# A change to a kernel

A Trainium2 kernel in raw Bass. Each change is traced through the code before it is run; then its result is given, and at the end why.

## The inputs

From the reference program:

~~~python
D_MODEL = 1024
BATCH = 1
SEQ = 256
DEPTH = 1
D_MIX = D_MODEL
SC_WIDTH = D_MIX // 4
SC_GROUPS = 4
SC_KERNEL = 3
GDN_WIDTH = D_MIX // 2
GDN_HEADS = 4
GDN_HEAD_DIM = GDN_WIDTH // GDN_HEADS
GDN_CONV = 4
GDN_CHUNK = 64
SB_WIDTH = D_MIX - SC_WIDTH - GDN_WIDTH
SB_HEADS = 4
SB_HEAD_DIM = SB_WIDTH // SB_HEADS
SB_BLOCK = 128
D_FF = 256 * ((8 * D_MODEL // 3 + 255) // 256)
FFN_CONV = 3
NORM_EPS = 1e-6
SPLIT_SIZES = (SC_WIDTH, SC_WIDTH, SC_WIDTH,
               GDN_WIDTH, GDN_WIDTH, GDN_WIDTH, GDN_WIDTH, GDN_HEADS, GDN_HEADS,
               SB_WIDTH, SB_WIDTH, SB_WIDTH)
D_IN_PROJ = 3 * SC_WIDTH + 4 * GDN_WIDTH + 2 * GDN_HEADS + 3 * SB_WIDTH
HEAD_DIM = 64
N_DIFF_HEADS = D_MODEL // 256
DIFF_WIDTH = N_DIFF_HEADS * 2 * HEAD_DIM
N_NAT_HEADS = D_MODEL // 128
NAT_WIDTH = N_NAT_HEADS * HEAD_DIM
MIX_WIDTH = DIFF_WIDTH + NAT_WIDTH
GRID_W = 64
NAT_KH_MAX = 8
NAT_KW = 16
Q_BLOCK = 128
N_EXPERTS = 32
TOP_K = 4
D_FF_EXPERT = D_MODEL
MOE_BLOCK = 128
def setup_inputs(seed=0):
    out = dict(first_inputs(seed))
    for name, value in second_inputs(seed + 1).items():
        if name != "x":
            out[name + "_2"] = value
    return out
def setup_inputs(seed=0):
    import zlib
    import numpy as np
    out = dict(_drawn_inputs(seed))
    spreads = {}
    factors = {'g_post_mix_2': 2.681,
     'lam_k2_2': 8.0,
     'g_subln_2': 2.942,
     'nat_rpb_2': 5.052,
     'g_post_ffn_2': 8.0,
     'b1_2': 8.0,
     'b2_2': 8.0}
    for name, (base, spread) in spreads.items():
        noise = np.random.default_rng([zlib.crc32(name.encode()), seed]).standard_normal(out[name].shape)
        drawn = base * np.exp(spread * noise) if base else spread * noise
        out[name] = __import__('jax').numpy.asarray(drawn.astype(out[name].dtype))
    for name, factor in factors.items():
        out[name] = (out[name] * factor).astype(out[name].dtype)
    return out
~~~

## The kernel

This version passes the check below. Parts that the changes do not touch are left out, as marked.

~~~python
from contextlib import ExitStack
import numpy as np
import concourse.bass as bass
from concourse import mybir
F32 = mybir.dt.float32
I32 = mybir.dt.int32
BF16 = mybir.dt.bfloat16
F32R = mybir.dt.float32r
ALU = mybir.AluOpType
ACT = mybir.ActivationFunctionType
AX_X = mybir.AxisListType.X
P = 128
D = 1024
L = 256
# ... lines 15 to 21 left out
NE = 32
TOPK = 4
CAP = 32
# ... lines 25 to 38 left out
NPMAX = 64
CO, _at = {}, 0
for _n, _w in (("ident", P), ("ones", P), ("slot", P), ("before", P), ("count", NPMAX),
# ... lines 42 to 54 left out
def first_block_and_moe(nc, consts, vecs, stream, bada, rows, natb, w1, w2, b1, b2, x, out):
    ctx = ExitStack()
    with ctx:
# ... lines 58 to 62 left out
        flat = ctx.enter_context(nc.psum_tensor("acc", [P, 8 * 512], F32))
        sems = {}
        def S(name):
            if name not in sems:
                sems[name] = ctx.enter_context(nc.semaphore(name))
            return sems[name]
# ... lines 69 to 91 left out
        def bank(b, n=1):
# ... lines 93 to 114 left out
        ident, ones, before, after = const("ident"), const("ones"), const("before"), const("after")
# ... lines 116 to 200 left out
        RM, PMT, GTT = temp(NPMAX), temp(256), temp(256)
        MAXPASS = L // CAP
# ... lines 203 to 207 left out
        AT, YS, GS, XG = temp(256), temp(256), temp(256), three(temp(256), 2)
        SG, SGT = three(temp(256), T), temp(256)
        PP, GP = three(temp(T * NPMAX), T), three(temp(T * NPMAX), T)
        OH, OHB = at(A8_AT, NPMAX), at(A8_AT + NPMAX, CAP // 2).bitcast(BF16)
        SEL = three(at(A8_AT + NPMAX + CAP // 2, T * CAP), T)
        passes = ctx.enter_context(nc.sbuf_tensor("passes", [1, 72 + 2 * NE], I32))
        H2R = XN
        LP, STACK, GATE4 = XN[:, 0, 0:256], AT[:, 0:NE], three(GS, T)
# ... lines 216 to 247 left out
        def _(sp):
# ... lines 249 to 309 left out
            def expert_in_turn(i, n):
                return sp.value_load(passes[0:1, bass.ds(72 + ESTEP * i + n // 6, 1)], min_val=0, max_val=NE - 1)
            def last_pass(i, n):
                return sp.value_load(passes[0:1, bass.ds(72 + NE + ESTEP * i + n // 6, 1)], min_val=0, max_val=NPMAX - 1)
# ... lines 314 to 338 left out
        def pe_norm(i):
            pe = nc.tensor
            pe.wait_ge(S("xn"), T * i)
            for k in range(KC):
                for t in range(T):
                    o = 512 * (k // 2) + 256 * (k % 2) + 128 * t
                    last = nc.tensor.transpose(flat[:, o:o + 128], XN[:, t, 128 * k:128 * k + 128], ident)
# ... lines 346 to 373 left out
        def split_columns(i, slot, hi, regions, norm=None, past_up=None):
            first = [len(regions) == 2 or j % 2 == 0 for j in range(len(regions))]
# ... lines 376 to 382 left out
            for j, (o, cols, t) in enumerate(regions):
                for k in range(KC):
                    if norm is not None and j == 0 and k % 2 == 0:
                        nc.tensor.wait_ge(S("x_split"), 4 * (norm - 1) + (X_ORDER if norm == 3 else IN_ORDER)[k // 2] + 1)
                    one(o, cols, t, wh, xh, start=(k == 0 and first[j]), stop=False, skip_group_check=True)
# ... lines 388 to 396 left out
        def in_regions(j):
            made = []
            for g in (2 * j, 2 * j + 1):
                a0 = 256 * (g % 2)
                for c in range(2):
                    o = flat[:, 512 * (g % 4) + 256 * c:512 * (g % 4) + 256 * c + 256]
                    if g in (8, 9, 10):
                        made.append((o, slice(a0, a0 + 256), c))
                    else:
                        made.append((o, slice(a0 + 128 * c, a0 + 128 * c + 128), None))
            return made
# ... lines 408 to 444 left out
        def _(pe):
            mm = nc.tensor.matmul
            def keep_busy(b, n, width):
                for _ in range(n):
                    mm(flat[:, 512 * b:512 * b + width], ident, at(CST, width), start=True, stop=True)
# ... lines 450 to 489 left out
            for m in range(M8):
                t, h = divmod(m, NH)
                last = nc.tensor.transpose(flat[:, 3072 + 128 * m:3072 + 128 * m + 128],
                                           KT[:, L * h + P * t:L * h + P * t + P], ident)
# ... lines 494 to 496 left out
            for m in range(M8):
                for b in range(2):
                    r, c = tile(b, m)
                    last = mm(flat[r, 2048 + GCH * m:2048 + GCH * m + GCH], XIT[r, c], ident[r, r], start=True, stop=True)
# ... lines 501 to 544 left out
            for m in range(M8):
                t, h = divmod(m, NH)
                last = nc.tensor.transpose(flat[:, 3072 + 128 * m:3072 + 128 * m + 128],
                                           VT[:, L * h + P * t:L * h + P * t + P], ident)
# ... lines 549 to 667 left out
            def turn_gated(t):
                pe.wait_ge(S("og"), t + 1)
                for h in range(NH):
                    last = nc.tensor.transpose(flat[:, 1024 + 512 * t + 128 * h:1024 + 512 * t + 128 * h + 128],
                                               OG[:, 512 * t + 128 * h:512 * t + 128 * h + 128], ident)
# ... lines 673 to 682 left out
            def picks(g, b):
                for k in range(4):
                    last = mm(flat[:, 512 * b + 4 * k:512 * b + 4 * k + 4], MODR[g][:, 128 * k:128 * k + 128], ident[:, 0:128:32],
                              start=True, stop=True)
                return last
            def gate_rows(i, b):
                for h in range(2):
                    q = 2 * i + h
                    last = mm(bank(b + h), ident[:, 32 * q:32 * q + 1].broadcast_to([P, P]), MODR[1 + i], start=True, stop=True)
# ... lines 692 to 789 left out
            def in2_regions(j):
                made = []
                for g in (2 * j, 2 * j + 1):
                    b, a0 = 4 + g % 3, 256 * (g % 2)
                    if j in (2, 5):
                        made.append((g, bank(b), slice(0, 512), g % 2, True, True))
                    else:
                        made += [(g, flat[:, 512 * b + 256 * c:512 * b + 256 * c + 256], slice(a0 + 128 * c, a0 + 128 * c + 128),
                                  None, c == 0, c == 1) for c in range(2)]
                return made
# ... lines 800 to 842 left out
            def turn(v):
# ... lines 844 to 846 left out
                for kt in range(T):
                    for qt in range(T):
                        o = 1024 + 512 * (v % 2) + 256 * kt + 128 * qt
                        last = nc.tensor.transpose(flat[:, o:o + 128],
                                                   PA[v % 2][:, 256 * qt + 128 * kt:256 * qt + 128 * kt + 128], ident)
# ... lines 852 to 862 left out
            def diff_turned():
                pe.wait_ge(*step("d_scaled"))
                for v in range(NH):
                    for qt in range(T):
                        o = (3584, 2048)[v // 2] + 256 * (v % 2) + 128 * qt
                        last = nc.tensor.transpose(flat[:, o:o + 128], DO[:, 256 * v + 128 * qt:256 * v + 128 * qt + 128], ident)
# ... lines 869 to 965 left out
            for k in range(4):
                nc.tensor.transpose(flat[:, 128 * k:128 * k + 128], HT[:, k, 0:128], ident)
# ... lines 968 to 972 left out
            for k in range(4, KC):
                last = nc.tensor.transpose(flat[:, 128 * k:128 * k + 128], HT[:, k, 0:128], ident)
# ... lines 975 to 979 left out
            mm(flat[:, 3104:3136], ones, MASK[:, 0, :], start=False, stop=True)
            for t in range(T):
                mm(flat[0:32, 3136:3137], MASK[:, t, :], ones[:, 0:1], start=(t == 0), stop=(t == T - 1))
            for t in range(T):
                last = mm(flat[0:32, 3137:3137 + NE], ones[:, 0:32], MASK[:, t, :], start=(t == 0), stop=(t == T - 1))
            last.then_inc(*signal("pos"))
            for k in range(KC):
                last = nc.tensor.transpose(flat[:, 1024 + 128 * k:1024 + 128 * k + 128], HT[:, k, 128:256], ident)
            last.then_inc(S("h2r"), 1)
            pe.wait_ge(*step("cnr"))
            mm(flat[0:32, 2560:2592], POS[0:32].broadcast_to([32, 32]), ident[0:32, 0:32], start=True, stop=True)
            mm(flat[0:32, 2592:2624], CNR[0:32].broadcast_to([32, 32]), ident[0:32, 0:32], start=True, stop=True)\
              .then_inc(*signal("posrow"))
            pe.wait_ge(S("gate"), 2)
            for t in range(T):
                o = 3584 + 128 * t
                nc.tensor.transpose(flat[0:32, o:o + 128], PM[:, t, :], ident)
                last = mm(flat[:, o + 256:o + 384], GATE4[:, t, :], ident, start=True, stop=True)
            last.then_inc(*signal("pmt"))
            pe.wait_ge(*step("perm"))
            mm(flat[0:1, 2624:2656], CCE[0:32], PERM[0:32], start=True, stop=True)
            mm(flat[0:1, 2656:2688], CNR[0:32], PERM[0:32], start=True, stop=True)
            mm(flat[0:1, 2688:2720], const("rank")[0:32, NE + 1:NE + 2], PERM[0:32], start=True, stop=True)
            mm(flat[0:1, 2720:2721], CNR[0:32], ones[0:32, 0:1], start=True, stop=True).then_inc(*signal("cum"))
            pe.wait_ge(*step("pmt_in"))
            pe.wait_ge(S("oh"), 2)
            for t in range(T):
                o = 2048 + NPMAX * t
                mm(flat[:, o:o + NPMAX], PMT[0:32, 128 * t:128 * t + 128], OH[0:32], start=True, stop=False)
                last = mm(flat[:, o:o + NPMAX], ones[0:32, :], RM[0:32], start=False, stop=True)
            last.then_inc(*signal("pp"))
            for t in range(T):
                o = 3584 + NPMAX * t
                last = mm(flat[:, o:o + NPMAX], GTT[0:32, 128 * t:128 * t + 128], OH[0:32], start=True, stop=True)
            last.then_inc(*signal("gp"))
            def gather():
                for t in range(T):
                    for q in range(4):
                        last = mm(flat[32 * q:32 * q + 32, 3072:3328], SEL[:, t, :], H2R[:, t, 256 * q:256 * q + 256],
                                  start=(t == 0), stop=(t == T - 1))
                last.then_inc(S("g"), 1)
            def gather_transpose():
                for b in range(2):
                    last = nc.tensor.transpose(flat[:, 3584 + 128 * b:3584 + 128 * b + 128], GS[:, 128 * b:128 * b + 128], ident)
                last.then_inc(S("h"), 1)
            def scatter(turn, signal):
                for q, t in ((0, turn), (2, turn), (1, 1 - turn), (3, 1 - turn)):
                    r = slice(32 * q, 32 * q + 32)
                    o = 1024 * t + 256 * q
                    last = mm(flat[:, o:o + 256], SGT[r, 128 * t:128 * t + 128], YS[r, :], start=False, stop=False,
                              skip_group_check=True)
                last.then_inc(S(signal), 1)
            def up1(loaded):
                for kk in range(4):
                    wp = loaded(kk)
                    for b in range(2):
                        for q in range(4):
                            last = mm(flat[32 * q:32 * q + 32, 2048:2560], XG[:, b, 32 * kk:32 * kk + 32],
                                      wp[:, 2048 * b + 512 * q:2048 * b + 512 * q + 512],
                                      start=(kk == 0 and b == 0), stop=(kk == 3 and b == 1))
                        if kk == 0 and b == 0:
                            for q in range(4):
                                mm(flat[32 * q:32 * q + 32, 2048:2560], OHB[0:3 * NE, :], B1P[0:3 * NE, 512 * q:512 * q + 512],
                                   start=False, stop=False)
                    if kk < 3:
                        last.then_inc(S("wused"), 1)
                last.then_inc(S("w1"), 1)
            def down1(loaded):
                for c in range(KC):
# ... lines 1049 to 1055 stand in the diff
                    if c == 3:
                        last.then_inc(S("w2_half"), 1)
                last.then_inc(S("w2"), 1)
            def up_pass(p, loaded):
                pe.wait_ge(S("xg"), p + 1)
                pe.wait_ge(S("ohb"), p + 1)
# ... lines 1062 to 1086 stand in the diff
            pe.wait_ge(S("g_in"), 1)
            gather_transpose()
            pe.wait_ge(S("b_in"), 64)
            for q in range(4):
                t, h = divmod(q, 2)
                r = slice(32 * q, 32 * q + 32)
                mm(bank(q), GTT[r, 128 * t:128 * t + 128], B2[r, 512 * h:512 * h + 512], start=True, stop=False, skip_group_check=True)\
                  .then_inc(S("b2_in"), 1)
            pe.wait_ge(S("b1_parts"), B1PARTS)
            pe.wait_ge(*step("cum_in"))
            for j in range(NE):
                def loaded(r):
                    n = 6 * j + r
                    s = n % NSLOT
                    pe.wait_ge(S(f"slot{s}_loaded"), 16 * (slot_base[s] + n // NSLOT + 1))
                    return slot_of(n)
                first = pe.value_load(passes[0:1, j:j + 1], min_val=0, max_val=NPMAX - 1)
                turns = pe.value_load(passes[0:1, j + NE:j + NE + 1], min_val=1, max_val=L // CAP)
# ... lines 1105 to 1111 stand in the diff
                n[0] += 1
                ins.then_inc(S(name), 1)
                eng.wait_ge(S(name), n[0])
            return link
        def table_of(func, to=1):
            nc.scalar.activation(warm[:, to:to + 1], warm[:, 0:1], func)
        def act_square(i):
            a = nc.scalar
            for t in range(1 if i == 1 else T):
                if i == 1:
                    a.wait_ge(S("x0_in"), 16)
                else:
                    a.wait_ge(S(f"x{i}"), t + 1)
                a.activation(XN[:, t, :], X[:, t, :], ACT.Square, accum_out=ssq[:, t:t + 1]).then_inc(S("ssq"), 1)
        def act_rstd(i):
            a = nc.scalar
            act_square(i)
            a.wait_ge(S("rinv"), NORMS.index(i) + 1)
            a.activation(rstd, mean, ACT.Sqrt).then_inc(S("rstd"), 1)
            a.wait_ge(S("vec_in"), 16)
        def act_x_hi(i, scale):
            a = nc.scalar
            act_rstd(i)
            for b in range(4):
                a.wait_ge(S("xT"), 4 * (i - 1) + b + 1)
                for k in (2 * b, 2 * b + 1):
                    last = a.activation(XHI[:, k, :], flat[:, 256 * k:256 * k + 256], ACT.Copy, scale=scale[:, k:k + 1])
                last.then_inc(S("x_hi"), 1)
        def act_norm(i, scale, shift):
            a = nc.scalar
            act_rstd(i)
            for b in (1, 3):
                a.wait_ge(S("xT"), 4 * (i - 1) + b + 1)
                for k in (2 * b, 2 * b + 1):
                    last = a.activation(HT[:, k, :], flat[:, 256 * k:256 * k + 256], ACT.Identity,
                                        bias=shift[:, k:k + 1], scale=scale[:, k:k + 1])
                last.then_inc(S("hT_act"), 1)
        def w_hi(eng, i):
            n = SPLIT[i]
            slot = piece(eng, n)
            if i >= 2:
                eng.wait_ge(S("hi_used"), i - 1)
                eng.wait_ge(S("lo_ready"), i - 1)
            if eng is nc.vector:
                eng.tensor_copy(HI[i % 2], slot).then_inc(S("hi_dve"), 1)
            else:
                eng.activation(HI[i % 2], slot, ACT.Copy).then_inc(S("hi_act"), 1)
        def w_lo(i):
            v, s = nc.vector, SPLIT[i] % NSLOT1
            wait_hi(v, i)
            v.tensor_tensor(LO[s], ring[:, s, :], HI[i % 2].bitcast(F32), ALU.subtract).then_inc(S("lo_ready"), 1)
        def rows_hi(n, dst, signal):
            a = nc.scalar
            a.activation(dst, piece(a, n), ACT.Copy).then_inc(S(signal), 1)
        def rows_lo(n, hi, ready, turn, signal):
            v, s = nc.vector, n % NSLOT1
            v.wait_ge(S(ready), turn)
            v.tensor_tensor(LO[s], ring[:, s, :], hi.bitcast(F32), ALU.subtract).then_inc(S(signal), 1)
        def dve_rstd(link, i):
            v = nc.vector
            v.wait_ge(S("ssq"), SQUARES[i])
            link(v.tensor_scalar(mean, ssq[:, 0:2], 1.0 / D, EPS, ALU.mult, ALU.add))
            v.reciprocal(mean, mean).then_inc(S("rinv"), 1)
            v.wait_ge(S("rstd"), NORMS.index(i) + 1)
            for t in range(T):
                v.tensor_scalar(XN[:, t, :], X[:, t, :], rstd[:, t:t + 1], None, ALU.mult).then_inc(S("xn"), 1)
        def dve_x_lo(i, scale):
            v = nc.vector
            for b in range(4):
# ... lines 1181 to 1204 left out
        def _(a):
# ... lines 1206 to 1210 left out
            f(three(HI[0], KC)[:, :, 256:512], three(piece(a, SPLIT[0]), KC)[:, :, 256:512], ACT.Copy).then_inc(S("hi0_act"), 1)
            w_hi(a, 1)
            a.wait_ge(*step("ab"))
            f(AB[0:16], flat[0:16, 2048:2304], ACT.Copy).then_inc(*signal("ab_in"))
# ... lines 1215 to 1221 left out
            def first_tap(j):
                dst = (KT, VT, QT)[j]
                for pp in range(2):
                    g = 2 * j + pp
                    a.wait_ge(S("proj"), g + 1)
                    for c in range(2):
                        ch = 2 * pp + c
                        last = f(dst[:, L * ch:L * ch + L], flat[:, 512 * (g % 4) + 256 * c:512 * (g % 4) + 256 * c + 256],
                                 ACT.Copy, scale=gconv[:, 4 * j + ch, 3:4])
                    last.then_inc(S("gconv_first"), 1)
            def copied(g, dst, func=ACT.Copy, scale=1.0):
# ... lines 1233 to 1251 left out
            for m in range(M8):
                f(KD[:, 128 * m:128 * m + 128], flat[:, 3072 + 128 * m:3072 + 128 * m + 128], ACT.Copy, scale=KDS[:, m:m + 1])
            for m in range(M8):
                last = f(VK[:, 256 * m + 128:256 * m + 256], flat[:, 3072 + 128 * m:3072 + 128 * m + 128], ACT.Copy, scale=EGC[:, m:m + 1])
# ... lines 1256 to 1259 left out
            f(XI, bank(4), ACT.Copy).then_inc(*signal("xi_in"))
# ... lines 1261 to 1263 left out
            def evacuate_y(l):
                a.wait_ge(S("y"), l)
                f(YL, bank(4), ACT.Copy).then_inc(S("yl"), 1)
# ... lines 1267 to 1275 left out
            for m in range(M8):
                last = f(VK[:, 256 * m:256 * m + 128], flat[:, 3072 + 128 * m:3072 + 128 * m + 128], ACT.Copy, scale=KNORM[:, m:m + 1])
# ... lines 1278 to 1290 left out
            f(three(U, M8), flat[:, 2048:4096].rearrange("p (m c) -> p m c", m=M8)[:, :, 0:128], ACT.Copy)
            f(three(NW, M8), flat[:, 2048:4096].rearrange("p (m c) -> p m c", m=M8)[:, :, 128:256], ACT.Copy, scale=-1.0)\
# ... lines 1293 to 1297 left out
            f(S1, bank(4), ACT.Copy).then_inc(*signal("s1"))
# ... lines 1299 to 1301 left out
            f(S2, bank(6), ACT.Copy).then_inc(*signal("s2_in"))
# ... lines 1303 to 1310 left out
            f(S3, bank(6), ACT.Copy).then_inc(*signal("s3_in"))
# ... lines 1312 to 1324 left out
            for t in range(T):
                a.wait_ge(S("y_turned"), t + 1)
                f(MO_YHI[:, 0:4, 128 * t:128 * t + 128], three(bank(2 + t), NH), ACT.Copy, scale=vec("gnorm")).then_inc(S("y_gdn_hi"), 1)
# ... lines 1328 to 1336 left out
            for hp in range(2):
                a.wait_ge(S("sb_o"), hp + 1)
                f(MO_YHI[:, 6 + hp, :], flat[:, 2048 + 512 * hp:2048 + 512 * hp + 256], ACT.Copy).then_inc(S("sb_y"), 1)
# ... lines 1340 to 1344 left out
            for j in range(PUP):
# ... lines 1346 to 1350 left out
                for c in range(4):
                    last = f(uc[:, 256 * c:256 * c + 256], flat[:, o + 256 * c:o + 256 * c + 256], ACT.Copy,
# ... lines 1353 to 1367 left out
            def projected(g):
                a.wait_ge(S("proj2"), g + 1)
                dst = (DQ, DK, DV, NQ, NK, NV)[g // 2][:, 512 * (g % 2):512 * (g % 2) + 512]
                f(dst, bank(4 + g % 3), ACT.Copy, scale=0.125 if g // 2 in (0, 3) else 1.0).then_inc(S("proj2_in"), 1)
# ... lines 1372 to 1378 left out
            def evac(v):
# ... lines 1380 to 1384 left out
                f(PT[v % 2], bank(2 + v % 2), ACT.Copy).then_inc(S("pt"), 1)
            def diff_o(v):
                a.wait_ge(S("ov"), v + 1)
                o = 3584 + 256 * (v % 2)
                f(DO[:, 256 * v:256 * v + 256], flat[:, o:o + 256], ACT.Copy)
# ... lines 1390 to 1393 left out
            def nat_y(p):
# ... lines 1395 to 1398 left out
                f(OUT_YHI[:, 4 + p, :], flat[:, o:o + 256], ACT.Copy)
                f(YN[p % 2], flat[:, o:o + 256], ACT.Copy).then_inc(S("nat_y"), 1)
# ... lines 1401 to 1428 left out
            diff_o(1)
            diff_o(2)
            evac(3)
            diff_o(3)
            projected(8)
            table_of(ACT.Sqrt, 2)
            projected(9)
            a.wait_ge(*step("d_var"))
            f(DRS, DVAR, ACT.Sqrt).then_inc(*signal("d_root"))
            table_of(ACT.Exp)
            a.wait_ge(S("hi_used"), i_in2 + 5)
            a.wait_ge(S("lo_ready"), i_in2 + 5)
            rows_hi(N_OF["out", 0], OUT_HI[0], "out_w_hi0")
            probs(8)
            probs(9)
            a.wait_ge(*used(N_OF["in2", 4]))
            rows_hi(N_OF["out", 1], OUT_HI[1], "out_w_hi1")
            a.wait_ge(*step("yd_turned"))
            a.wait_ge(S("hi_used"), i_in2 + 6)
            f(OUT_YHI[:, 0:2, :], three(bank(7), 2), ACT.Copy, scale=sub8)
            f(OUT_YHI[:, 2:4, :], three(bank(4), 2), ACT.Copy, scale=sub8).then_inc(*signal("yd_hi"))
            probs(10)
            evac(4)
            projected(10)
            probs(11)
            projected(11)
            evac(5)
            probs(12)
            probs(13)
            evac(6)
            evac(7)
            nat_y(0)
            probs(14)
            probs(15)
            evac(8)
            evac(9)
            nat_y(1)
            nat_y(2)
            evac(10)
            evac(11)
            nat_y(3)
            table_of(ACT.Sqrt)
            for i in range(4):
                a.wait_ge(S("out_done"), i + 1)
                f((bank(1), bank(2), bank(3), XN[:, 1, 512:1024])[i], bank(OUT_BANKS[i]), ACT.Square, accum_out=ssq[:, i:i + 1]).then_inc(S("ssq"), 1)
            a.wait_ge(S("rinv"), NORMS.index("m") + 1)
            f(rstd, mean, ACT.Sqrt).then_inc(S("rstd"), 1)
            act_norm(4, GW2, MODC[:, 16:24])
            a.wait_ge(*step("lgp"))
            f(LP, flat[:, 2048:2304], ACT.Copy).then_inc(*signal("lgp_in"))
            table_of(ACT.Exp)
            a.wait_ge(*step("lgs"))
            f(EE, EE, ACT.Exp).then_inc(*signal("ee"))
            a.wait_ge(S("h2r"), 1)
            f(H2R[:, 0, :], bank(0, 2), ACT.Copy).then_inc(S("h2r_in"), 1)
            a.wait_ge(*step("pmt"))
            f(PMT[0:32], flat[0:32, 3584:3840], ACT.Copy)
            f(GTT, flat[:, 3840:4096], ACT.Copy).then_inc(*signal("pmt_in"))
            a.wait_ge(S("h2r"), 2)
            f(H2R[:, 1, :], bank(2, 2), ACT.Copy).then_inc(S("h2r_in"), 1)
            a.wait_ge(S("h"), 1)
            f(XG.rearrange("p a b -> p (a b)"), flat[:, 3584:3840], ACT.Copy).then_inc(S("xg"), 1)
            a.wait_ge(*step("cum_in"))
            n_passes = a.value_load(passes[0:1, 64:65], min_val=NE, max_val=NPMAX - 1)
            with a.Fori(0, NE) as j:
                first = a.value_load(passes[0:1, bass.ds(j, 1)], min_val=0, max_val=NPMAX - 1)
                turns = a.value_load(passes[0:1, bass.ds(j + NE, 1)], min_val=1, max_val=MAXPASS)
                with a.Fori(0, turns) as r:
# ... lines 1497 to 1514 stand in the diff
            f(rstd, mean, ACT.Sqrt).then_inc(S("rstd"), 1)
        @block.vector
        def _(v):
            link = linked(v, "dve_chain")
            tt, ts, stt = v.tensor_tensor, v.tensor_scalar, v.scalar_tensor_tensor
            v.memset(warm, 1.0).then_inc(S("warm"), 1)
            v.memset(HT[:, 0:2, :], 1.0).then_inc(S("warm"), 1)
            v.wait_ge(S("x1_in"), 16)
            stt(XN[:, 1, :], X[:, 1, :], 1.0, X[:, 1, :], ALU.mult, ALU.mult, accum_out=ssq[:, 1:2]).then_inc(S("ssq"), 1)
            dve_rstd(link, 1)
            v.wait_ge(S("vec_in"), 16)
            link(v.tensor_copy(WAB[:, :, 0:8], three(vec("ab"), KC)))
            tt(WAB[:, :, 8:16], three(vec("ab"), KC), WAB[:, :, 0:8].bitcast(F32), ALU.subtract)
            v.wait_ge(S("ident_in"), 16)
            tt(PAIR[0:16], ident[0:16, 0:8], ident[0:16, 8:16], ALU.add).then_inc(*signal("wab"))
            dve_x_lo(1, vec("norm_mix"))
            v.tensor_copy(three(HI[0], KC)[:, :, 0:256], three(piece(v, SPLIT[0]), KC)[:, :, 0:256]).then_inc(S("hi_dve"), 1)
            v.wait_ge(S("hi0_act"), 1)
            w_lo(0)
            v.wait_ge(S("const_in"), 16)
            ab = flat[:, 2560:2576].rearrange("p (t c) -> p t c", t=T)
            v.wait_ge(*step("ab_sum"))
            link(tt(three(u8, T), ab[:, :, 0:4], vec("dtb").unsqueeze(1).broadcast_to([P, T, 4]), ALU.add))
            v.tensor_copy(three(e8, T), ab[:, :, 4:8])
            link(stt(v8, u8, -1.0, u8, ALU.mult, ALU.max))
            ts(u8, u8, 0.0, None, ALU.max).then_inc(*signal("gu"))
            w_lo(1)
            v.wait_ge(*step("e_gates"))
            link(ts(e8, e8, 1.0, None, ALU.add))
            v.reciprocal(BET, e8)
            v.wait_ge(*step("gl"))
            link(tt(u8, u8, v8, ALU.add))
            stt(three(A8, T), three(u8, T), -1.0, ea4.unsqueeze(1).broadcast_to([P, T, 4]), ALU.mult, ALU.mult).then_inc(*signal("a8"))
            v.wait_ge(*step("gcol"))
            v.tensor_copy(GLAST, flat[:, 2056:2064])
            link(v.tensor_copy(GCOL, flat[:, 2048:2056]))
            tt(EGL, GLAST, GCOL, ALU.subtract).then_inc(*signal("egl"))
            m64 = lambda z: z.unsqueeze(2).broadcast_to([P, M8, GCH])
            link(tt(three(GM, M8), later.unsqueeze(1).broadcast_to([P, M8, GCH]), m64(GCOL), ALU.add))
            gconv = three(vec("gconv"), 12)
            def taps(j):
                dst = (KT, VT, QT)[j]
                for pp in range(2):
                    g = 2 * j + pp
                    v.wait_ge(S("gconv_first"), g + 1)
                    for tap in (2, 1, 0):
                        sh = 3 - tap
                        for c in range(2):
                            ch = 2 * pp + c
                            o = 512 * (g % 4) + 256 * c
                            d = dst[:, L * ch + sh:L * ch + L]
                            last = stt(d, flat[:, o:o + 256 - sh], gconv[:, 4 * j + ch, tap:tap + 1], d, ALU.mult, ALU.add)
                        if tap:
                            link(last)
                    last.then_inc(S("gconv_done"), 1)
            taps(0)
            v.wait_ge(*step("decays"))
            gb = flat[:, 3072:4096].rearrange("p (m c) -> p m c", m=M8)
            for b in range(2):
                r = slice(GCH * b, GCH * b + GCH)
                last = tt(three(DT, M8)[r], gb[r, :, GCH * b:GCH * b + GCH], three(GM, M8)[r], ALU.subtract)
            last.then_inc(*signal("dt_arg"))
            w_lo(2)
            v.wait_ge(*step("kk"))
            link(tt(three(YL, M8), three(bank(5), M8), eye.unsqueeze(1).broadcast_to([P, M8, GCH]), ALU.mult))
            link(v.tensor_reduce(SK, three(YL, M8), AX_X, ALU.add))
            link(ts(SK, SK, EPS, None, ALU.add))
            link(v.reciprocal(BR, SK))
# ... lines 1583 to 1625 left out
            for h in range(NH):
                last = stt(A1T[:, 128 * h:128 * h + 128], ident, eg[:, h, 127:128], flat[:, 3072 + 128 * h:3072 + 128 * h + 128], ALU.mult, ALU.add)
# ... lines 1628 to 1632 left out
            for h in range(NH):
                last = stt(A2T[:, 128 * h:128 * h + 128], ident, eg[:, NH + h, 63:64], flat[:, 3584 + 128 * h:3584 + 128 * h + 128], ALU.mult, ALU.add)
# ... lines 1635 to 1896 left out
                v.wait_ge(S("by_gate"), 4 if which == "m" else 8)
                for t in range(T):
                    stt(X[:, t, :], XN[:, t, :], rstd[:, t:t + 1], X[:, t, :], ALU.mult, ALU.add).then_inc(S(signal), 1)
            gated("m", OUT_BANKS, G1B, "x4")
            v.wait_ge(S("x4"), T)
            dve_rstd(link, 4)
            dve_hT(4, GW2, MODC[:, 16:24])
            v.tensor_reduce(STACK, ident.rearrange("p (q e) -> p e q", q=4), AX_X, ALU.add).then_inc(*signal("stack"))
            v.memset(IR[:, :, 4:8], -3.0e38)
            link(v.memset(LX[:, :, 32:36], -3.0e38))
            v.wait_ge(*step("lg"))
            link(tt(LG, three(flat[:, 2560:2624], T), vec("brt").unsqueeze(1).broadcast_to([P, T, NE]), ALU.add))
            link(v.tensor_copy(LX[:, :, 0:32], LG))
            for t in range(T):
                link(v.max(V8[:, t, :], LG[:, t, :]))
            link(v.tensor_copy(IR[:, :, 0:4], V8[:, :, 0:4]))
            for t in range(T):
                link(v.match_replace(MR[:, t, 0:36], IR[:, t, :], LX[:, t, 0:36], 3.0e38))
            tt(MASK, MR[:, :, 0:32], LG, ALU.not_equal).then_inc(*signal("mask"))
            tt(EE, LG, V8[:, :, 0:1].broadcast_to([P, T, NE]), ALU.subtract).then_inc(*signal("lgs"))
            v.wait_ge(*step("mask"))
            v.wait_ge(*step("ee"))
            link(tt(EE, EE, MASK, ALU.mult))
            link(v.tensor_reduce(GSUM, EE, AX_X, ALU.add))
            link(v.reciprocal(GSUM, GSUM))
            tt(GATE4.rearrange("p t (q e) -> p t q e", q=4), EE.unsqueeze(2).broadcast_to([P, T, 4, NE]),
               GSUM.unsqueeze(2).unsqueeze(3).broadcast_to([P, T, 4, NE]), ALU.mult).then_inc(S("gate"), 1)
            v.wait_ge(*step("pos"))
            link(stt(PM, MASK, -1000.0, three(flat[:, 3072:3136], T), ALU.mult, ALU.add))
            ts(PM, PM, 1000.0, None, ALU.add).then_inc(S("gate"), 1)
            cnt, count, rank = flat[0:32, 3136:3137], const("count")[0:32, :], const("rank")[0:32, :]
            ts(KEY[0:32], cnt, float(NE), rank[:, NE:NE + 1], ALU.mult, ALU.add)
            link(ts(C32[0:32], cnt, 1.0 / CAP, None, ALU.mult))
            link(stt(KEYS[0:32], flat[0:32, 3137:3137 + NE], float(NE), rank[:, 0:NE], ALU.mult, ALU.add))
            ts(ABOVE[0:32, 1, :], count[:, 0:NE], C32[0:32], None, ALU.is_lt)
            link(ts(ABOVE[0:32, 0, :], KEYS[0:32], KEY[0:32], None, ALU.is_gt))
            link(v.tensor_reduce(RANK[0:32], ABOVE[0:32], AX_X, ALU.add))
            ts(CNR[0:32], RANK[0:32, 1:2], 1.0, None, ALU.max)
            stt(KEYS[0:32], rank[:, NE + 8:], RANK[0:32, 0:1], count[:, 0:NE], ALU.is_equal, ALU.mult,
                accum_out=POS[0:32]).then_inc(*signal("cnr"))
            v.wait_ge(*step("cnr"))
            ts(PERM[0:32], count[:, 0:NE], POS[0:32], None, ALU.is_equal)
            v.wait_ge(*step("posrow"))
            link(ts(KEYS[0:32], flat[0:32, 2560:2592], POS[0:32], None, ALU.is_lt))
            link(tt(KEYS[0:32], KEYS[0:32], flat[0:32, 2592:2624], ALU.mult))
            v.tensor_reduce(CCE[0:32], KEYS[0:32], AX_X, ALU.add).then_inc(*signal("perm"))
            v.wait_ge(*step("perm"))
            link(tt(CCI[0:32], CCE[0:32], CNR[0:32], ALU.add))
            link(ts(OH[0:32], count, CCI[0:32], None, ALU.is_lt))
            stt(OH[0:32], count, CCE[0:32], OH[0:32], ALU.is_ge, ALU.mult).then_inc(S("oh"), 1)
            link(ts(RM[0:32], count, CCE[0:32], -float(CAP), ALU.subtract, ALU.mult))
            v.wait_ge(S("oh"), 1)
            tt(RM[0:32], RM[0:32], OH[0:32], ALU.mult).then_inc(S("oh"), 1)
            slot = const("slot")
            def select(p):
                for t in range(T):
                    last = ts(SEL[:, t, :], slot[:, 0:CAP], PP[:, t, bass.ds(p, 1)], None, ALU.is_equal)
                last.then_inc(S("sel"), 1)
            v.wait_ge(*step("cum"))
            v.tensor_copy(passes[0:1, 0:32], flat[0:1, 2624:2656])
            v.tensor_copy(passes[0:1, 32:64], flat[0:1, 2656:2688])
            link(v.tensor_copy(LAST[0:1], flat[0:1, 2624:2656]))
            stt(passes[0:1, 72 + NE:72 + 2 * NE], LAST[0:1], -1.0, flat[0:1, 2656:2688], ALU.add, ALU.add)
            v.tensor_copy(passes[0:1, 72:72 + NE], flat[0:1, 2688:2720])
            v.tensor_copy(passes[0:1, 64:65], flat[0:1, 2720:2721]).then_inc(*signal("cum_in"))
            v.wait_ge(*step("pp"))
            link(v.tensor_copy(PP, three(flat[:, 2048:2048 + T * NPMAX], T)))
            select(0)
            for part in (1, 2):
# ... lines 1966 to 1972 stand in the diff
            def bias_row(p):
                v.tensor_copy(OHB[0:3 * NE, :], OH[0:3 * NE, bass.ds(p, 1)].broadcast_to([3 * NE, CAP])).then_inc(S("ohb"), 1)
            def select_gated(p):
                for t in range(T):
                    last = ts(SG[:, t, :], slot, PP[:, t, bass.ds(p, 1)], GP[:, t, bass.ds(p, 1)], ALU.is_equal, ALU.mult)
                last.then_inc(S("sg"), 1)
            def swiglu(p):
                v.wait_ge(S("w1"), p + 1)
                ts(GLU, flat[:, 2048:2304], 7.0, None, ALU.min).then_inc(S("glu"), 1)
                ts(LIN, flat[:, 2304:2560], 7.0, -7.0, ALU.min, ALU.max).then_inc(S("lin"), 1)
                v.wait_ge(S("lin"), p + 1)
                v.wait_ge(S("glu"), p + 1)
                stt(LIN, LIN, 1.0, GLU, ALU.add, ALU.mult).then_inc(S("hid"), 1)
                v.wait_ge(S("hid"), p + 1)
                v.wait_ge(S("sig"), p + 1)
                tt(LIN, LIN, SIG, ALU.mult).then_inc(S("act"), 1)
            bias_row(0)
            select_gated(0)
            v.wait_ge(S("g"), 1)
            v.tensor_copy(GS, flat[:, 3072:3328]).then_inc(S("g_in"), 1)
            v.wait_ge(*step("cum_in"))
            with v.Fori(0, NE) as j:
                first = v.value_load(passes[0:1, bass.ds(j, 1)], min_val=0, max_val=NPMAX - 1)
                turns = v.value_load(passes[0:1, bass.ds(j + NE, 1)], min_val=1, max_val=MAXPASS)
                with v.Fori(0, turns) as r:
                    p = pass_of(first, r)
                    v.wait_ge(S("g"), p + 1)
# ... lines 2000 to 2008 stand in the diff
                    v.wait_ge(S("scat_a"), p + 1)
                    v.tensor_copy(AT, ATALL[:, bass.ds(256 * r, 256)]).then_inc(S("at_in"), 1)
                    v.wait_ge(S("sgtp"), p + 1)
                    select_gated(p + 1)
            gated("e", (0, 1, 2, 3), G2B, "x5")
def _constants():
    c = np.zeros((P, NCONST), np.float32)
    i, j = np.arange(P)[:, None], np.arange(P)[None, :]
    def put(name, a):
        o, w = CO[name]
        c[:, o:o + w] = a
    chunk = (i // GCH) == (j // GCH)
    put("ident", i == j)
    put("ones", 1.0)
    put("before", i < j)
    put("after", i > j)
    put("slot", j % CAP)
    put("count", np.broadcast_to(np.arange(NPMAX)[None], (P, NPMAX)))
    put("upto", (i <= j) & chunk)
    put("same", chunk)
    row, col = np.arange(P)[:, None] % GCH, np.arange(GCH)[None, :]
    put("level", np.concatenate([-1.0 * (((row >> (l + 1)) == (col >> (l + 1))) & ((row >> l) % 2 == 0) & ((col >> l) % 2 == 1))
                                 for l in range(6)], 1))
    put("eye", row == col)
    put("later", BIG * (col < row))
    put("dist", np.concatenate([np.abs(np.arange(L)[None] - (P * t + i)) for t in range(T)], 1))
    col = np.arange(P)[:, None] % 64
    start = np.clip(col - 8, 0, 48)
    cc = np.arange(64)[None]
    e = np.arange(NE)
    key = NE - 1 - e + 1.0e6 * (e == 0) + 0.5e6 * (e == 1)
    rank = np.zeros((P, 2 * NE + 8), np.float32)
    rank[:, 0:NE] = key
    rank[0:NE, NE], rank[0:NE, NE + 1] = key, e
    pairs = [(NE - 1 - i, 2 + i) for k in range(5) for i in (k, k + 5, k + 10)]
    rank[:, NE + 8:] = [0, 1] + [r for pair in pairs for r in pair]
    put("rank", rank)
    put("window", np.where((cc >= start) & (cc < start + 16), 0.0, -BIG))
    return c
def _layout(inputs):
    g = {k: np.asarray(v) for k, v in inputs.items()}
    def cols(v):
        return v.reshape(-1, P).T
    vec = np.zeros((P, NVEC), np.float32)
    def put(name, a):
        o, w = VO[name]
        vec[:a.shape[0], o:o + w] = a
    put("norm_mix", cols(g["w_norm_mix"][0]))
    put("norm_ffn", cols(g["w_norm_ffn"][0]))
    put("pre_mix", cols(g["g_pre_mix_2"][0]))
    put("pre_ffn", cols(g["g_pre_ffn_2"][0]))
    put("sconv", g["w_sconv"][0].reshape(3, 2, P).transpose(2, 1, 0).reshape(P, 6))
    gc = g["w_gdn_conv"][0].reshape(4, 3, 4, P)[:, [1, 2, 0]]
    put("gconv", gc.transpose(3, 1, 2, 0).reshape(P, 48))
    put("gnorm", g["w_gdn_norm"][0][:, None])
    put("subln", g["g_subln_2"][0][:, None])
    put("lam", np.stack([g[n][0] for n in ("lam_q1_2", "lam_q2_2", "lam_k1_2", "lam_k2_2")], 1))
    put("c", cols(g["c_2"][0]))
    win = g["w_mix_in"][0]
    put("ab", win[:, 2816:2824].reshape(KC, P, 8).transpose(1, 0, 2).reshape(P, 64))
    put("alog", np.broadcast_to(g["gdn_a_log"], (P, 4)))
    put("dtb", np.broadcast_to(g["gdn_dt_bias"], (P, 4)))
    put("brt", np.broadcast_to(g["b_router_2"], (P, NE)))
    fc = g["w_ffn_conv"][0].reshape(3, 2, PUP, 2, P)
    put("fconv", fc.transpose(4, 2, 1, 3, 0).reshape(P, PUP * 12))
    put("router", g["w_router_2"][0].reshape(KC, P, NE).transpose(1, 0, 2).reshape(P, KC * NE))
    def by_columns(w):
        return w.reshape(KC, P, -1, 512).transpose(2, 1, 0, 3).reshape(-1, P, NPIECE)
    def by_rows(w):
# ... lines 2078 to 2117 left out
~~~

## The check

Each version is built for the chip and then run in the instruction-level simulator with its race detector on. The run must end, and the outputs must be finite and agree with the reference within bounds. A version can fail by a data race, a semaphore race, a deadlock, NaN or inf, wrong values, a read of memory that it has not written, or a refusal by the build. The simulator fills memory that was never written with NaN and refuses most reads of bytes that still belong to an earlier tile. The race detector takes semaphore waits and drains, with what follows from them, as order. Queue order serves between TensorE's matmuls and transposes, except in the row-tile case below; on another engine it does not order a compute instruction's write after an earlier compute instruction's read, whatever the distance. It also counts as data races, when nothing orders them, two engines on one PSUM bank and 32-partition quadrant, reads included; two matmuls from different row tiles of one tiling mode into one bank and quadrant; and two Pool instructions in which different Q7 cores both read or both write the same 16 partitions, the cores being counted from each operand's start partition. A wait on an engine's compute instruction covers its earlier compute instructions. Most reads of SBUF or PSUM bytes last written under another tensor's name are refused, padding included.

## Change 1, to the kernel above

~~~diff
--- before.py
+++ after.py
@@ -1049,7 +1049,7 @@
                     if c % 4 == 0:
                         wp = loaded(4 + c // 4)
                     for q in range(4):
-                        last = mm(flat[32 * q:32 * q + 32, 3072:3328],
+                        last = mm(flat[32 * q:32 * q + 32, 2816:3072],
                                   AT[:, 128 * (c % 2) + 32 * (c // 2):128 * (c % 2) + 32 * (c // 2) + 32],
                                   wp[:, 1024 * (c % 4) + 256 * q:1024 * (c % 4) + 256 * q + 256],
                                   start=(c == 0), stop=(c == KC - 1))
@@ -1062,25 +1062,26 @@
                 up1(loaded)
                 pe.wait_ge(S("sel"), p + 2)
                 gather()
+                pe.wait_ge(S("g_in"), p + 2)
+                gather_transpose()
                 pe.wait_ge(S("act"), p + 1)
                 for b in range(2):
                     last = nc.tensor.transpose(flat[:, 2560 + 128 * b:2560 + 128 * b + 128], LIN[:, 128 * b:128 * b + 128], ident)
                 last.then_inc(S("at"), 1)
-                pe.wait_ge(S("g_in"), p + 2)
-                gather_transpose()
-            def down_pass(p, loaded):
+            def down_pass(p, gathered, loaded):
+                pe.wait_ge(S("y_in"), p + 1)
+                pe.wait_ge(S("sgt_in"), p + 1)
+                pe.wait_ge(S("b2_in"), 4)
+                scatter(0, "scat_a")
                 pe.wait_ge(S("sg"), p + 1)
+                pe.wait_ge(S("xg"), gathered)
                 for t in range(T):
-                    last = nc.tensor.transpose(flat[:, 2048 + 128 * t:2048 + 128 * t + 128], SG[:, t, :], ident)
+                    last = nc.tensor.transpose(flat[:, 3840 + 128 * t:3840 + 128 * t + 128], SG[:, t, :], ident)
                 last.then_inc(S("sgtp"), 1)
+                pe.wait_ge(S("scat_a"), p + 1)
+                scatter(1, "scat")
                 pe.wait_ge(S("at_in"), p + 1)
                 down1(loaded)
-                pe.wait_ge(S("b2_in"), 4)
-                pe.wait_ge(S("sgt_in"), p + 1)
-                pe.wait_ge(S("y_in"), p + 1)
-                scatter(0, "scat_a")
-                pe.wait_ge(S("scat_a"), p + 2)
-                scatter(1, "scat")
             pe.wait_ge(S("sel"), 1)
             pe.wait_ge(S("h2r_in"), 2)
             gather()
@@ -1105,7 +1106,13 @@
                 with pe.Fori(0, turns) as r:
                     up_pass(first + r, loaded)
                 with pe.Fori(0, turns) as r:
-                    down_pass(first + r, loaded)
+                    down_pass(first + r, first + turns + 1, loaded)
+            n_passes = pe.value_load(passes[0:1, 64:65], min_val=NE, max_val=NPMAX - 1)
+            pe.wait_ge(S("y_in"), n_passes + 1)
+            pe.wait_ge(S("sgt_in"), n_passes + 1)
+            scatter(0, "scat_a")
+            pe.wait_ge(S("scat_a"), n_passes + 1)
+            scatter(1, "scat")
         def linked(eng, name):
             n = [0]
             def link(ins):
@@ -1497,18 +1504,21 @@
                     p = first + r
                     a.wait_ge(S("glu"), p + 1)
                     f(SIG, GLU, ACT.Sigmoid, scale=1.702).then_inc(S("sig"), 1)
+                    a.wait_ge(S("g"), p + 2)
+                    f(GS, flat[:, 3072:3328], ACT.Copy).then_inc(S("g_in"), 1)
+                    a.wait_ge(S("h"), p + 2)
+                    f(XG.rearrange("p a b -> p (a b)"), flat[:, 3584:3840], ACT.Copy).then_inc(S("xg"), 1)
                     a.wait_ge(S("at"), p + 1)
                     f(ATALL[:, bass.ds(256 * r, 256)], flat[:, 2560:2816], ACT.Copy).then_inc(S("at_kept"), 1)
-                    a.wait_ge(S("h"), p + 2)
-                    f(XG.rearrange("p a b -> p (a b)"), flat[:, 3584:3840], ACT.Copy).then_inc(S("xg"), 1)
                 with a.Fori(0, turns) as r:
                     p = first + r
                     a.wait_ge(S("sgtp"), p + 1)
-                    f(SGT, flat[:, 2048:2304], ACT.Copy).then_inc(S("sgt_in"), 1)
+                    a.wait_ge(S("scat"), p + 1)
+                    f(SGT, flat[:, 3840:4096], ACT.Copy).then_inc(S("sgt_in"), 1)
                     a.wait_ge(S("w2"), p + 1)
-                    f(YS, flat[:, 3072:3328], ACT.Copy).then_inc(S("y_in"), 1)
+                    f(YS, flat[:, 2816:3072], ACT.Copy).then_inc(S("y_in"), 1)
             table_of(ACT.Sqrt)
-            a.wait_ge(S("scat"), n_passes)
+            a.wait_ge(S("scat"), n_passes + 1)
             for i in range(4):
                 f(bank(4 + i), bank(i), ACT.Square, accum_out=ssq[:, i:i + 1]).then_inc(S("ssq"), 1)
             a.wait_ge(S("rinv"), NORMS.index("e") + 1)
@@ -1966,7 +1976,8 @@
                 link(v.tensor_copy(OH[NE * part:NE * part + NE, :], OH[0:NE, :]))
             v.wait_ge(*step("gp"))
             link(v.tensor_copy(GP, three(flat[:, 3584:3584 + T * NPMAX], T)))
-            v.memset(AT, 0.0).then_inc(S("scat_a"), 1)
+            v.memset(SGT, 0.0).then_inc(S("sgt_in"), 1)
+            v.memset(YS, 0.0).then_inc(S("y_in"), 1)
             def pass_of(first, r):
                 return nc.s_assert_within(first + r, 0, NPMAX - 2, skip_runtime_bounds_check_because=(
                     "256 tokens with 4 experts each fill at most 63 passes of 32 tokens over 32 experts"))
@@ -2000,9 +2011,6 @@
                     select(p + 1)
                     swiglu(p)
                     bias_row(p + 1)
-                    v.wait_ge(S("g"), p + 2)
-                    v.wait_ge(S("h"), p + 1)
-                    v.tensor_copy(GS, flat[:, 3072:3328]).then_inc(S("g_in"), 1)
                 with v.Fori(0, turns) as r:
                     p = pass_of(first, r)
                     v.wait_ge(S("at_kept"), p + 1)
~~~

### Trace

1. Hunks in order.
 - `down1`: output moves from flat 3072:3328 (bank 6) to 2816:3072 (bank 5).
 - `up_pass`: `g_in` wait and `gather_transpose` move ahead of the `act` wait and the LIN transposes (2560:2816, bank 5, signal `at`).
 - `down_pass`: scatters of the previous pass come first; SG transposes move from 2048 (bank 4) to 3840:4096 (bank 7) behind an `xg` wait; `down1` comes last.
 - PE tail: one final scatter pair after `n_passes`.
 - ACT up loop: the GS copy arrives from DVE; order is now SIG, GS, XG, ATALL. ACT down loop: a `scat` wait is added, SGT reads 3840, YS reads 2816. The final `scat` wait becomes `n_passes + 1`.
 - DVE: `memset(AT)` with `scat_a` becomes memsets of SGT (`sgt_in`) and YS (`y_in`); the GS copy and its `g`, `h` waits go.

2. Counts. `y_in` and `sgt_in` start at 1 from the memsets, and pass q raises them to q+2. `down_pass(p)` waits for p+1, so it sees pass p-1, or the zeros when p=0. `scat_a` reaches p+1 in pass p and n_passes+1 in the tail; `scat` does the same. `xg` starts at 1 and reaches first+turns+1 after the last up pass. The last `y_in` value is n_passes+1, which is what the tail waits for. These agree.

3. Could it deadlock? In the up pass, PE `up1` gives `w1`, DVE gives `glu`, ACT gives `sig`. `gather` needs `sel` p+2, set by `select(p + 1)` ahead of `swiglu(p)`. ACT then takes `g` p+2, gives `g_in`, PE gives `h`, ACT gives `xg`. PE then waits `act`, which needs only `sig`. In the down pass, ACT's `scat` p+1 comes from `scatter(1, "scat")`, which needs only the previous `sgt_in`. DVE's `scat_a` p+1 comes from `scatter(0, ...)` at the head of the pass. No cycle appears.

4. Two engines increment `sgt_in`, `y_in` and `g_in`. ACT's first `sgt_in` follows `scat` 1, which follows PE's wait on the DVE memset increment. ACT's first `y_in` follows `w2` 1, behind PE's wait on `y_in` 1. ACT's first `g_in` follows `g` 2, after PE took `g_in` 1. All ordered.

5. SBUF reuse.
 - GS: ACT's write for p+1 follows its own earlier wait on `h` p+1, so PE has read the old GS.
 - XG: rewritten after `h` p+2, behind `up1` on PE.
 - YS: rewritten after `w2` p+1, issued after both scatters of that pass; a wait on an engine's compute instruction covers its earlier compute instructions.
 - SGT: rewritten after `a.wait_ge(S("scat"), p + 1)`.
 - AT: DVE rewrites it after `scat_a` p+1, later on PE than `down1(p-1)`.
 - The removed `memset(AT)` leaves no reader short, because `down1` waits `at_in`, set after the copy.

6. Banks 4, 6 and 7. Bank 4: `up1(p)` waits `ohb` p+1, which follows DVE's reads for the pass before. Bank 6: the next `gather` follows PE's `g_in` wait, so ACT's GS read is done. Bank 7: the SG transposes wait for the expert's last `xg`, so ACT's read of 3584:3840 is finished; the next SG transposes wait `sgt_in` p+1, and the next `gather_transpose` waits a `g_in` that ACT issues after its SGT copy. Clean.

7. Bank 5 (2560:3072) now carries two things: LIN transposes at 2560:2816, read by ACT into ATALL, and `down1` output at 2816:3072, read by ACT into YS. Each pairing must be ordered, because the PSUM page of the Trainium skill says that different columns of one bank and quadrant still collide.
 - LIN transposes against an earlier YS read: PE waits `act` p+1, hence `sig` p+1, which ACT issues after its previous YS copy. Ordered.
 - LIN transposes of the second up pass against the first ATALL read: the same `sig` chain covers it.
 - `down1(p+1)` against the YS read of p: `pe.wait_ge(S("y_in"), p + 1)` taken with the later p covers it.
 - `down1(first)` against the ATALL read of the *last* up pass: is that ordered?

8. Take first=0, turns=1. `down1(0)` waits `at_in` 1; DVE issued that after `at_kept` 1, the only ATALL read of this expert. Ordered.

9. Take first=0, turns=2. ACT runs, for r=1: SIG, GS (`g_in` 3), XG (`xg` 3), then waits `at` 2 and copies bank 5 (`at_kept` 2). PE, after issuing the transposes for `at` 2, enters `down_pass(0, 3)`. Its waits, PE's own `b2_in` 4 and the slot waits in `loaded` aside, are:
 - `y_in` 1 and `sgt_in` 1: DVE memsets or earlier.
 - `sg` 1: DVE, earlier.
 - `xg` 3: ACT's XG copy, which now stands *before* the ATALL copy. In the old order the XG copy followed it, so this wait would have covered it.
 - `scat_a` 1: PE's own.
 - `at_in` 1: DVE after `at_kept` 1 and `scat_a` 1; `at_kept` 1 is r=0's copy.
 
 DVE's first loop contains `select`, `swiglu` and `bias_row`; the visible ACT signal in it is `sig`, again ahead of the ATALL copy. DVE reaches the `at_kept` 1 wait with that value already met. So nothing printed puts `at_kept` 2 before `down1(0)`.

10. Could `loaded(4 + c // 4)` bring the order? It waits for a weight slot's DMA. The SP lines are left out; the printed signals that free weights (`wused`, `w1`, `w2_half`, `w2`) come from PE, so no ACT read is seen in that chain.

11. Does turns ≥ 2 occur? 256 tokens × 4 experts over 32 experts averages exactly 32 = CAP per expert, so any unevenness gives some expert more than 32 tokens and two passes. `MAXPASS` of 8 allows it. Then PE writes bank 5, all four quadrants, while ACT's read of 2560:2816 is unordered with it.

12. Weighing. Values should survive in most timings, since PE has scatters and transposes to run before `down1`, but the detector counts order, not elapsed time. The semaphore counts, buffer reuse and banks 4, 6 and 7 close. The forecast is a PSUM bank conflict in bank 5 between `down1(first)` and the last ATALL copy, at the first expert with two passes.

Verdict before the run: it fails with a data race (chance of passing: 13 in 100).

### Result

The version failed with a data race.

~~~text
PsumBankConflict: PSUM bank conflict (core 0): PE WRITE(acc) and the earlier Activation READ(acc) both use PSUM bank 5, partitions 0-31, and nothing orders them: the earlier instruction is Activation instruction #356 and engine PE is only synchronized with Activation instructions through #355.
Prior Instruction I-9739 : ACT Activation out=[dt.float32@high_part_set:R[Activation_tmp_9737][[20300, 128], [1, 256]]] in=[dt.float32@acc_set+2560:[[4096, 128], [1, 256]], 0, 1, 0] func=ActivationFunctionType.Copy  update:S[at_kept]++1
Current Instruction I-4698 :  PE Matmult wait:S[slot2_loaded]>=224 out=[dt.float32@acc_set+2816:[[4096, 32], [1, 256]]] in=[dt.float32@low_set+8192:[[32768, 128], [1, 256]], dt.float32@high_part_set+16792:[[20300, 128], [1, 32]]] start_tensor_calc=True stop_tensor_calc=False tile_size=(128, 32) tile_position=(0, 0) 
~~~

## Trying a fix

Step 9 found this fault: bank 5, partitions 0-31, acc+2816 written by `down1` while Activation #356 (`at_kept`, acc+2560) is unordered, PE being synchronized only through #355. PE must wait for the expert's last `at_kept`, first + turns, before `down1`; ACT's new copy order can stay.

~~~diff
--- before.py
+++ after.py
@@ -1075,5 +1075,5 @@
                 scatter(0, "scat_a")
                 pe.wait_ge(S("sg"), p + 1)
-                pe.wait_ge(S("xg"), gathered)
+                pe.wait_ge(S("xg"), gathered + 1)
                 for t in range(T):
                     last = nc.tensor.transpose(flat[:, 3840 + 128 * t:3840 + 128 * t + 128], SG[:, t, :], ident)
@@ -1082,4 +1082,5 @@
                 scatter(1, "scat")
                 pe.wait_ge(S("at_in"), p + 1)
+                pe.wait_ge(S("at_kept"), gathered)
                 down1(loaded)
             pe.wait_ge(S("sel"), 1)
@@ -1107,5 +1108,5 @@
                     up_pass(first + r, loaded)
                 with pe.Fori(0, turns) as r:
-                    down_pass(first + r, first + turns + 1, loaded)
+                    down_pass(first + r, first + turns, loaded)
             n_passes = pe.value_load(passes[0:1, 64:65], min_val=NE, max_val=NPMAX - 1)
             pe.wait_ge(S("y_in"), n_passes + 1)
~~~

`at_kept` starts at 0 and rises once per up pass, so first + turns covers every ATALL copy of the expert. ACT reaches it with `at` values PE has already issued, so no cycle arises. `gathered + 1` keeps the `xg` count. The remaining risk is a second fault hidden behind this one, such as the early memsets of SGT and YS over storage whose layout is left out, or the weight stream; the other printed pairings close. Chance of passing: 80 in 100.

The patched version passed the check.

The run confirms that the added `at_kept` wait closes the race and hid no second fault; the patched version was not run on a chip. It cures the fault and gives up the overlap of `down1(first)` with the last `ATALL` copy. "PE must wait for the expert's last `at_kept`" is too strong: with `XG` copied after `ATALL`, the `xg` wait would cover it. The memset risk was a guess at left-out layout.

## Why change 1 failed

The rule that decides the case is that two engines must not use one PSUM bank and 32-partition quadrant with nothing ordering them, even at disjoint columns; it stands in the check and in the Trainium skill's PSUM page. Before the change `down1` wrote 3072:3328, bank 6, so it shared no bank with the `ATALL` copy.

That page measured such overlaps raising `PSUM_COLLISION` and returning wrong reads, so on a chip the `ATALL` copy could read wrong data whenever the two overlap. The overlap itself is not run on a chip.

The trace in hindsight. The forecast was right. Step 9 decided it, and step 7 supplied the bank. The message settles step 10's doubt: the slot wait brings no order after that copy. Step 10 leaned on left-out SP lines. Step 11 infers two passes from 1024 / 32 = 32; the message agrees, since with one turn `at_in` would cover the only copy. Step 12's "at the first expert with two passes" is not shown by the message, which names no expert. Two steps are worded too strongly, without harm to the verdict. Step 1 puts both scatters first in `down_pass`, but `scatter(1, "scat")` stands after the SG transposes. Step 3 says that this scatter "needs only the previous `sgt_in`", but PE passes its `y_in`, `sg`, `xg` and `scat_a` waits before it as well; all of these are raised by earlier work, so there is still no cycle.

To carry over. When a matmul's output moves into a PSUM bank and quadrant that another engine also reads, find the wait, direct or through another engine, that covers that engine's last earlier read of them across the whole loop, not only the read of the same pass. When instructions are reordered on the reading engine, check which signals still follow that read.
